# A change to a kernel

A Trainium2 kernel in Tile. Each change is traced through the code before it is run; then its result is given, and at the end why.

## The inputs

From the reference program:

~~~python
D_MODEL = 1024
BATCH = 1
SEQ = 256
DEPTH = 2
GRID_W = 64
CTX_LEN = 256
BRANCH_WIDTH = 512
N_BRANCH = 3
LRU_WIDTH = BRANCH_WIDTH
LRU_BLOCKS = 8
LRU_BLOCK = LRU_WIDTH // LRU_BLOCKS
LRU_C = 8.0
CONV_W = 4
CONV_LEFT = 2
HG_HEADS = 4
HG_DK = 128
HG_DV = BRANCH_WIDTH // HG_HEADS
HG_QK = HG_HEADS * HG_DK
HG_WIDTH = HG_HEADS * HG_DV
HG_CHUNK = 64
NA_HEADS = 8
NA_DH = BRANCH_WIDTH // NA_HEADS
NA_WIDTH = NA_HEADS * NA_DH
WIN_R = 8
WIN_C = 16
ROPE_BASE = 10000.0
MASK_VALUE = -1e30
D_FF = 4 * D_MODEL
EPS = 1e-6
PROJ_SIZES = (LRU_WIDTH, LRU_WIDTH, HG_QK, 2 * HG_QK, HG_WIDTH, HG_WIDTH, 3 * NA_WIDTH, N_BRANCH * D_MODEL)
D_IN = sum(PROJ_SIZES)
kernel_name = 'hybrid_rglru_hgrn2_natten_dit_block'
F32 = jnp.float32
_drawn_inputs = setup_inputs
def setup_inputs(seed: int = 0) -> dict:
    key = jax.random.key(seed)
    ks = jax.random.split(key, 26)
    def nrm(k, shape, s):
        return jax.random.normal(k, shape, F32) * s
    a0 = jax.random.uniform(ks[15], (DEPTH, 2, LRU_WIDTH), F32, 0.9, 0.999)
    root = a0 ** (1.0 / LRU_C)
    lru_lambda = jnp.log(root) - jnp.log1p(-root)
    return {
        'x': nrm(ks[0], (BATCH, SEQ, D_MODEL), 1.0),
        'c': nrm(ks[1], (BATCH, D_MODEL), 1.0),
        'ctx': nrm(ks[2], (BATCH, CTX_LEN, D_MODEL), 1.0),
        'c_ctx': nrm(ks[3], (D_MODEL,), 1.0),
        'ada_w': nrm(ks[4], (DEPTH, D_MODEL, 6 * D_MODEL), 0.5 * D_MODEL ** -0.5),
        'ada_b': nrm(ks[5], (DEPTH, 6 * D_MODEL), 0.02),
        'norm1_g': 1.0 + nrm(ks[6], (DEPTH, D_MODEL), 0.02),
        'norm2_g': 1.0 + nrm(ks[7], (DEPTH, D_MODEL), 0.02),
        'w_in': nrm(ks[8], (DEPTH, D_MODEL, D_IN), D_MODEL ** -0.5),
        'conv_w': nrm(ks[9], (DEPTH, CONV_W, LRU_WIDTH), CONV_W ** -0.5),
        'conv_b': nrm(ks[10], (DEPTH, LRU_WIDTH), 0.02),
        'lru_wa': nrm(ks[11], (DEPTH, 2, LRU_BLOCKS, LRU_BLOCK, LRU_BLOCK), LRU_BLOCK ** -0.5),
        'lru_ba': nrm(ks[12], (DEPTH, 2, LRU_WIDTH), 0.02),
        'lru_wx': nrm(ks[13], (DEPTH, 2, LRU_BLOCKS, LRU_BLOCK, LRU_BLOCK), LRU_BLOCK ** -0.5),
        'lru_bx': nrm(ks[14], (DEPTH, 2, LRU_WIDTH), 0.02),
        'lru_lambda': lru_lambda,
        'hg_lb_logits': nrm(ks[16], (2, DEPTH, HG_QK), 0.1),
        'hg_norm_g': 1.0 + nrm(ks[17], (DEPTH, HG_DV), 0.02),
        'na_q_norm_g': 1.0 + nrm(ks[18], (DEPTH, NA_DH), 0.02),
        'na_k_norm_g': 1.0 + nrm(ks[19], (DEPTH, NA_DH), 0.02),
        'na_rpb': nrm(ks[20], (DEPTH, NA_HEADS, 2 * WIN_R - 1, 2 * WIN_C - 1), 0.1),
        'w_branch': nrm(ks[21], (DEPTH, N_BRANCH, BRANCH_WIDTH, D_MODEL), BRANCH_WIDTH ** -0.5),
        'w_out': nrm(ks[22], (DEPTH, D_MODEL, D_MODEL), D_MODEL ** -0.5),
        'ffn_w1': nrm(ks[23], (DEPTH, D_MODEL, D_FF), D_MODEL ** -0.5),
        'ffn_w2': nrm(ks[24], (DEPTH, D_FF, D_MODEL), D_FF ** -0.5),
    }
def setup_inputs(seed=0):
    import zlib
    import numpy as np
    out = dict(_drawn_inputs(seed))
    spreads = {}
    factors = {'norm1_g': 4.786,
     'norm2_g': 4.712,
     'lru_ba': 30.378,
     'lru_bx': 22.491,
     'hg_lb_logits': 64.0,
     'hg_norm_g': 64.0,
     'na_q_norm_g': 24.288,
     'na_k_norm_g': 23.277,
     'na_rpb': 36.054,
     'conv_b': 2.839}
    for name, (base, spread) in spreads.items():
        noise = np.random.default_rng([zlib.crc32(name.encode()), seed]).standard_normal(out[name].shape)
        drawn = base * np.exp(spread * noise) if base else spread * noise
        out[name] = __import__('jax').numpy.asarray(drawn.astype(out[name].dtype))
    for name, factor in factors.items():
        out[name] = (out[name] * factor).astype(out[name].dtype)
    return out
~~~

## The kernel

This version passes the check below. Parts that the changes do not touch are left out, as marked.

~~~python
from collections import deque
from contextlib import ExitStack
import numpy as np
import concourse.bass as bass
import concourse.tile as tile
from concourse import mybir
from concourse._compat import with_exitstack
F32 = mybir.dt.float32
F32R = mybir.dt.float32r
I32 = mybir.dt.int32
U8 = mybir.dt.uint8
AF = mybir.ActivationFunctionType
ALU = mybir.AluOpType
AX = mybir.AxisListType
P = 128
D = 1024
KD = D // P
TL = 256
T2 = 512
DEPTH = 2
EPS = 1e-6
NPIECE = 148
NLEV = 7
BRANCH_ORDER = (1, 0, 2)
FIRST = {0: ("ff", "fb", "hq"), 1: ("ff", "fb", "ak", "ax")}
MERGE = {
    0: "0ggggggppgpgp 1ggpggpggpggp 2ggpggpggpggp",
    1: "0gggggggg 1gggggggg 0pppp 1pppp 2gggggggg 2pppp",
}
MIX_ORDER = ("ff", "fb", "hq", "tok0", "tok1", "aq", "ak", "og", "ax", "ag")
CAPACITY, LIMIT = 1.7, 3.0
N2, N4 = 25, 13
SPACING = {"H": 2, "A": 3, "L": 3, "N": 1, "X": 2}
PRM = {}
_o = 0
for _n, _w in (
    ("g1", 8), ("g2", 8), ("ada_b", 48), ("conv_w", 16), ("conv_b", 4), ("ba", 8), ("bx", 8),
    ("lam", 8), ("lbl", 16), ("hgg", 1), ("qg", 1), ("kg", 1),
):
    PRM[_n] = (_o, _w)
    _o += _w
NPRM = _o
NMOD = 64
def merge_order(l):
    count = {}
    for part in MERGE[l].split():
        bi = int(part[0])
        for what in part[1:]:
            i = count.get((bi, what), 0)
            count[bi, what] = i + 1
            yield bi, BRANCH_ORDER[bi], {"g": "gate", "p": "proj"}[what], i
def piece_index():
    idx, n = {}, 0
    def add(key):
        nonlocal n
        idx[key] = n
        n += 1
    for j in range(4):
        for nm in MIX_ORDER:
            add((nm, j))
    for _, br, what, i in merge_order(0):
        add((what, br, i))
    for d in range(8):
        add(("out", d))
    for q in range(4):
        for i in range(8):
            add(("f1", q, i))
    for q in range(4):
        for d in range(8):
            add(("f2", q, d))
    assert n == NPIECE
    return idx
PIECE = piece_index()
class Piece:
    def __init__(self, keys, body, pre=None, post=None):
        self.keys, self.body, self.pre, self.post = keys, body, pre, post
class Lanes:
    def __init__(self):
        self.lanes, self.next, self.now, self.load = {}, {}, 0, 0.0
    def start(self, lane, steps):
        self.lanes.setdefault(lane, deque()).append(steps)
        self.next.setdefault(lane, 0)
    def step(self, lane):
        q = self.lanes.get(lane)
        while q:
            try:
                self.load += next(q[0]) or 0.0
                self.next[lane] = self.now + max(SPACING[lane], self.load / CAPACITY + 1)
                return True
            except StopIteration:
                q.popleft()
        return False
    def tick(self):
        self.now += 1
        self.load = max(0.0, self.load - CAPACITY)
        for lane in sorted(self.lanes, key=lambda x: self.next[x]):
            if self.next[lane] <= self.now and (self.load <= LIMIT or lane in "NX") and self.step(lane):
                break
    def flush(self, *lanes):
        for lane in lanes:
            while self.step(lane):
                pass
class State:
    pass
@with_exitstack
def hybrid_kernel(
    ctx: ExitStack, tc: tile.TileContext, xT, cT, wpack, ada0w, adaw, prm, lruw, biasd, consts, cs, gfr, masks, out
):
    nc = tc.nc
    ctx.enter_context(tc.manual_schedule(engines={mybir.EngineType.PE}))
    pool = lambda name, bufs=1, **kw: ctx.enter_context(tc.tile_pool(name=name, bufs=bufs, **kw))
    cpool = pool("const")
    wpool = pool("w")
    big = pool("big")
    ps = pool("ps", space=bass.MemoryType.PSUM)
    PSUM_BUFS = {"acc": 2, "H": 2, "A": 2, "AV": 1, "L": 1}
    wk = pool("work")
    def scr(name):
        return two_k(name)
    def two_k(name, dt=F32):
        return wk.tile([P, T2], dt, tag="t2", name=name, bufs=N2)
    def four_k(name, shape=(2, T2), dt=F32):
        return wk.tile([P] + list(shape), dt, tag="t4", name=name, bufs=N4)
    def psum(tag, name):
        return ps.tile([P, T2], F32, tag=tag, name=name, bufs=PSUM_BUFS[tag])
    turn = [0]
    def acc4(name):
        turn[0] += 1
        return psum(("acc", "H")[turn[0] % 2], name)
    con = cpool.tile([P, 2, P], F32, name="con")
    sel = cpool.tile([P, 2], F32, name="sel")
    cst = cpool.tile([P, 2, 2, 64], F32, name="cst")
    gf = [cpool.tile([P, 4, 64], F32, name=f"gf{l}") for l in range(DEPTH)]
    ctab = cpool.tile([P, 2, 2, 2, 2, 64], F32, name="ctab")
    msk = cpool.tile([P, NLEV, P], U8, name="msk")
    cond = cpool.tile([P, KD, 2], F32, name="cond")
    cs32 = cpool.tile([P, KD, 32], F32, name="cs32")
    epst = cpool.tile([P, 2], F32, name="epst")
    pr = [[cpool.tile([P, n], F32, name=f"prm{l}{n}") for n in (NMOD, NPRM - NMOD)] for l in range(DEPTH)]
    h = big.tile([P, KD, T2], F32, name="h")
    ident, ones = con[:, 0, :], con[:, 1, :]
    lbs, s8, hb, hg4, qg8 = [], [], [], [], []
    def par(l, nm):
        o, w = PRM[nm]
        return pr[l][0][:, o:o + w] if o < NMOD else pr[l][1][:, o - NMOD:o - NMOD + w]
    def arriving(l, key):
        raw = wpool.tile([P, 1024], F32, tag="raw", name="raw", bufs=3)
        nc.sync.dma_start(out=raw, in_=wpack[l * NPIECE + PIECE[key]])
        return raw
    def weights(l, key, raw=None):
        cols = 2 * P if key[0] in ("tok0", "tok1", "proj") else P
        raw = arriving(l, key) if raw is None else raw
        lo = wpool.tile([P, 1024], F32R, tag="wlo", name="wlo", bufs=4)
        hi = wpool.tile([P, 1024], F32R, tag="whi", name="whi", bufs=4)
        split(hi, lo, raw)
        v = lambda t: t.rearrange("p (k c) -> p k c", c=cols)
        return v(hi), v(lo)
    def split(hi, lo, src, scale=None):
        if scale is None:
            nc.scalar.copy(hi, src)
            nc.vector.tensor_tensor(out=lo, in0=src, in1=hi.bitcast(F32), op=ALU.subtract)
        else:
            nc.scalar.mul(hi, src, scale)
            nc.vector.scalar_tensor_tensor(
                out=lo, in0=src, scalar=scale, in1=hi.bitcast(F32), op0=ALU.mult, op1=ALU.subtract
            )
    def mm3(dst, w, x, nk, c0, c1):
        whi, wlo = w
        d = dst[:, c0:c1]
        run = 4 if c1 - c0 <= TL else 2
        for k in range(nk):
            xhi, xlo = (t[:, c0:c1] for t in x(k))
            nc.tensor.matmul(d, lhsT=whi[:, k, :], rhs=xhi, start=(k == 0), stop=False)
            nc.tensor.matmul(d, lhsT=whi[:, k, :], rhs=xlo, start=False, stop=False)
            nc.tensor.matmul(d, lhsT=wlo[:, k, :], rhs=xhi, start=False, stop=(k == nk - 1))
            if k % run == run - 1:
                yield
    def by_k(u):
        return lambda k: (u[0][:, k], u[1][:, k])
    def layer_scalars():
        lg = par(0, "lbl").rearrange("p (d l h) -> p d l h", d=2, l=DEPTH)
        mx = cpool.tile([P, 2, 4], F32, name="lbmx")
        nc.vector.tensor_max(mx, lg[:, :, 0, :], lg[:, :, 1, :])
        e = cpool.tile([P, 2, DEPTH, 4], F32, name="lbe")
        for l in range(DEPTH):
            nc.vector.tensor_sub(e[:, :, l, :], lg[:, :, l, :], mx)
        nc.scalar.activation(e, e, AF.Exp)
        sm = cpool.tile([P, 2, 4], F32, name="lbsm")
        nc.vector.tensor_add(sm, e[:, :, 0, :], e[:, :, 1, :])
        nc.vector.reciprocal(sm, sm)
        for l in range(DEPTH):
            nc.vector.tensor_mul(e[:, :, l, :], e[:, :, l, :], sm)
        cum = cpool.tile([P, 2, 4], F32, name="lbcum")
        for l in range(DEPTH):
            lb = cpool.tile([P, 2, 2, 4], F32, name=f"lb{l}")
            if l == 0:
                nc.vector.tensor_copy(cum, e[:, :, 0, :])
            else:
                nc.vector.tensor_add(cum, cum, e[:, :, l, :])
            nc.vector.tensor_sub(lb[:, 0], cum, e[:, :, 0, :])
            nc.vector.tensor_scalar(out=lb[:, 1], in0=lb[:, 0], scalar1=-0.5, scalar2=0.5, op0=ALU.mult, op1=ALU.add)
            nc.vector.tensor_scalar(out=lb[:, 0], in0=lb[:, 0], scalar1=0.5, scalar2=0.5, op0=ALU.mult, op1=ALU.add)
            lbs.append(lb)
        for l in range(DEPTH):
            lam = par(l, "lam")
            ab = cpool.tile([P, 8], F32, name=f"lab{l}")
            nc.vector.tensor_scalar_mul(ab, lam, -1.0)
            nc.vector.tensor_max(ab, ab, lam)
            y = cpool.tile([P, 8], F32, name=f"ly{l}")
            nc.scalar.activation(y, ab, AF.Exp, scale=-1.0)
            z = cpool.tile([P, 8], F32, name=f"lz{l}")
            nc.vector.tensor_scalar_add(z, y, 2.0)
            nc.vector.reciprocal(z, z)
            nc.vector.tensor_mul(z, z, y)
            z2 = cpool.tile([P, 8], F32, name=f"lz2{l}")
            nc.vector.tensor_mul(z2, z, z)
            q = cpool.tile([P, 8], F32, name=f"lq{l}")
            nc.vector.tensor_scalar(out=q, in0=z2, scalar1=2.0 / 17, scalar2=2.0 / 15, op0=ALU.mult, op1=ALU.add)
            for n in (13, 11, 9, 7, 5, 3, 1):
                nc.vector.tensor_mul(q, q, z2)
                nc.vector.tensor_scalar_add(q, q, 2.0 / n)
            nc.vector.tensor_mul(q, q, z)
            nc.vector.tensor_scalar(out=ab, in0=lam, scalar1=-1.0, scalar2=0.0, op0=ALU.mult, op1=ALU.max)
            nc.vector.tensor_add(q, q, ab)
            s = cpool.tile([P, 2, 8], F32, name=f"s8{l}")
            nc.vector.tensor_scalar_mul(s[:, 0], q, -4.0)
            nc.vector.tensor_scalar_mul(s[:, 1], q, 2.0)
            s8.append(s)
            b = cpool.tile([P, 2, 8], F32, name=f"hb{l}")
            nc.vector.tensor_scalar_mul(b[:, 0], par(l, "ba"), 0.5)
            nc.vector.tensor_scalar_mul(b[:, 1], par(l, "bx"), 0.5)
            hb.append(b)
            g4 = cpool.tile([P, 1], F32, name=f"hg4{l}")
            nc.vector.tensor_scalar_mul(g4, par(l, "hgg"), 0.25)
            hg4.append(g4)
            g8 = cpool.tile([P, 1], F32, name=f"qg8{l}")
            nc.vector.tensor_scalar_mul(g8, par(l, "qg"), 0.125)
            qg8.append(g8)
    def rope_tables(l):
        for qk in range(2):
            for sc in range(2):
                g = gf[l][:, 2 * sc + qk, :]
                for hd in range(2):
                    for tt in range(2):
                        nc.vector.tensor_tensor(out=ctab[:, qk, sc, tt, hd, :], in0=cst[:, sc, tt, :], in1=g, op=ALU.mult)
    mod = [cpool.tile([P, 3, 2, 16], F32, name=f"mod{l}") for l in range(DEPTH)]
    def ada(l, third, ahead):
        while lanes.lanes.get("A") or lanes.lanes.get("L"):
            yield
        pa = psum("AV", f"ada{l}{third}")
        raws = deque()
        for n in range(2 * KD + ahead):
            if n < 2 * KD:
                raw = four_k("araw")
                nc.sync.dma_start(out=raw, in_=adaw[(l * 3 + third - 1) * 2 * KD + n].rearrange("p (a b) -> p a b", a=2))
                raws.append(raw)
            if n >= ahead:
                raw = raws.popleft()
                k = (n - ahead) // 2
                for i in range(2):
                    r0 = 64 * ((n - ahead) % 2) + 32 * i
                    nc.tensor.matmul(pa[r0:r0 + 32, :], lhsT=cs32[:, k, :], rhs=raw[:, i], start=(k == 0), stop=(k == KD - 1))
            yield
        sb = scr("adasb")
        nc.vector.tensor_copy(sb, pa)
        yield
        pt = psum("L", f"adat{l}{third}")
        for m in range(4):
            nc.tensor.transpose(pt[:, m * P:(m + 1) * P], sb[:, m * P:(m + 1) * P], ident)
        src = pt.rearrange("p (m g r) -> p m g r", m=4, g=4)
        bsl = par(l, "ada_b")[:, third * 16:(third + 1) * 16].rearrange("p (g m) -> p m g", m=4)
        for s in range(2):
            dst = mod[l][:, third, s, :].rearrange("p (g m) -> p m g", m=4)
            nc.vector.tensor_tensor(out=dst, in0=src[:, :, :, s], in1=bsl, op=ALU.add)
    def mods(l, section, s):
        return mod[l][:, section // 2, s, (section % 2) * 8:(section % 2) * 8 + 8]
    sacc = [None, None, {}]
    def new_sums():
        t = scr("sums")
        sacc[0], sacc[1] = t[:, :TL], t[:, TL:]
    def square(d, s):
        sl = slice(s * TL, (s + 1) * TL)
        if d == 0:
            nc.scalar.activation(sacc[s], h[:, d, sl], AF.Square)
        else:
            sq = scr("sqt")
            nc.scalar.activation(sq[:, :TL], h[:, d, sl], AF.Square)
            if d < KD - 1:
                nc.vector.tensor_add(sacc[s], sacc[s], sq[:, :TL])
            else:
                sacc[2][s] = sq
    def column_sums(parts, n, tag="A"):
        p_ = psum(tag, "nss")
        for c in range(n):
            for i, t in enumerate(parts):
                nc.tensor.matmul(
                    p_[:, c:c + 1], lhsT=t[:, c * P:(c + 1) * P], rhs=ones[:, 0:1], start=(i == 0), stop=(i == len(parts) - 1)
                )
        return p_
    def column_rstd(p_, n, name):
        t = cpool.tile([P, 3, 4], F32, name=name)
        return small_rstd(p_[:, :n], D, n, [t[:, i, :n] for i in range(3)])
    def spread(r, n, tag="A"):
        p_ = psum(tag, "rst")
        for c in range(n):
            col = r[:, c:c + 1]
            nc.tensor.transpose(
                p_[:, c * P:(c + 1) * P], bass.AP(tensor=col.tensor, offset=col.offset, ap=[list(col.ap[0]), [0, P]]), ident
            )
        return p_
    def new_u():
        return big.tile([P, KD, T2], F32R, tag="xhi", name="xhi"), big.tile([P, KD, T2], F32R, tag="xlo", name="xlo")
    def norm_scale(l, s, nm, sc_section):
        return cpool.tile([P, 8], F32, name=f"A_{nm}{l}{s}")
    def modulated(u, r, a, b, k, s):
        hi, lo = u
        sl = slice(s * TL, (s + 1) * TL)
        t = scr("ut")[:, :TL]
        nc.vector.scalar_tensor_tensor(
            out=t, in0=h[:, k, sl], scalar=a[:, k:k + 1], in1=r[:, :TL], op0=ALU.mult, op1=ALU.mult
        )
        nc.scalar.activation(hi[:, k, sl], t, AF.Identity, bias=b[:, k:k + 1])
        nc.vector.scalar_tensor_tensor(
            out=lo[:, k, sl], in0=t, scalar=b[:, k:k + 1], in1=hi[:, k, sl].bitcast(F32), op0=ALU.add, op1=ALU.subtract
        )
    def normed(u, l, s, nm, sc_section, sh_section, delay):
        for _ in range(delay):
            yield
        p_ = column_sums([sacc[s], sacc[2][s]], 2)
        r = column_rstd(p_, 2, f"r_{nm}{l}{s}")
        a = norm_scale(l, s, nm, sc_section)
        nc.vector.scalar_tensor_tensor(
            out=a, in0=mods(l, sc_section, s), scalar=1.0, in1=par(l, nm), op0=ALU.add, op1=ALU.mult
        )
        yield 0.9
        r = spread(r, 2)
        for k in range(KD):
            modulated(u, r, a, mods(l, sh_section, s), k, s)
    def custom(t, off, dims):
        base = t if isinstance(t, bass.AP) else t[:]
        return bass.AP(tensor=base.tensor, offset=base.offset + off, ap=[list(base.ap[0])] + [list(x) for x in dims])
    def small_rstd(ss, n, rows, temps):
        v, r, t = temps
        nc.vector.tensor_scalar(out=v, in0=ss, scalar1=1.0 / n, scalar2=EPS, op0=ALU.mult, op1=ALU.add)
        nc.vector.tensor_scalar(out=t.bitcast(I32), in0=v.bitcast(I32), scalar1=1, scalar2=None, op0=ALU.logical_shift_right)
        nc.vector.tensor_scalar(
            out=r.bitcast(I32), in0=t.bitcast(I32), scalar1=-1.0, scalar2=float(0x5F3759DF), op0=ALU.mult, op1=ALU.add
        )
        for _ in range(3):
            nc.vector.tensor_mul(t, r, r)
            nc.vector.scalar_tensor_tensor(out=t, in0=t, scalar=-0.5, in1=v, op0=ALU.mult, op1=ALU.mult)
            nc.vector.scalar_tensor_tensor(out=r, in0=t, scalar=1.5, in1=r, op0=ALU.add, op1=ALU.mult)
        return r
    st = State()
    lanes = Lanes()
    def first_half():
        q_ = lanes.lanes["N"]
        while len(q_) > 1 and lanes.step("N"):
            pass
    def hgrn(l, j, TF, Q, vtok, sog, ys):
        Tq = T2 if l == 0 else TL
        ns = Tq // TL
        nt = Tq // P
        KK, QQ, At = four_k("KK"), four_k("QQ"), four_k("At", (4, TL))
        aux = two_k("aux")
        used = [0]
        def room(n):
            used[0] += n
            return aux[:, used[0] - n:used[0]]
        ks = scr("ks")
        nc.scalar.activation(KK, TF, AF.Identity, bias=1.0, scale=-1.0)
        nc.vector.tensor_add(ks[:, :Tq], KK[:, 0, :Tq], KK[:, 1, :Tq])
        diag = custom(At, 0, [[2 * TL, ns], [TL + P, 2], [1, P]])
        off = custom(At, P, [[2 * TL, ns], [TL - P, 2], [1, P]])
        def bc(c):
            return bass.AP(tensor=c.tensor, offset=c.offset, ap=[list(c.ap[0]), [0, ns], [0, 2], [1, P]])
        def v4(p_):
            return p_[:, :Tq].rearrange("p (s a t) -> p s a t", a=2, t=P)
        def mixed(t, hh, c0, n):
            return custom(t, c0, [[2 * hh, n // (2 * hh)], [T2 + hh, 2], [1, hh]])
        def gather_k(lev):
            hh = 1 << lev
            km = scr("km")
            nc.vector.tensor_copy(custom(km, 0, [[2 * hh, Tq // (2 * hh)], [hh, 2], [1, hh]]), mixed(KK, hh, 0, Tq))
            return km
        km = gather_k(0)
        nc.vector.tensor_mul(QQ[:, 0, :Tq], Q[:, :Tq], TF[:, 1, :Tq])
        nc.vector.tensor_mul(QQ[:, 1, :Tq], Q[:, :Tq], TF[:, 0, :Tq])
        yield 2.3 * Tq / T2
        p_ = psum("H", "lv")
        for i in range(nt):
            sl = slice(i * P, (i + 1) * P)
            nc.tensor.matmul(p_[:, sl], lhsT=ks[:, sl], rhs=Q[:, sl], start=True, stop=True)
        nc.vector.tensor_tensor(out=diag, in0=v4(p_), in1=bc(ident), op=ALU.mult)
        yield 0.6 * Tq / T2
        Tt = TF[:]
        width = T2
        for lev in range(8):
            hh = 1 << lev
            p_ = psum("H", "lv")
            if lev < 7:
                for i in range(nt):
                    nc.tensor.matmul(
                        p_[:, i * P:(i + 1) * P], lhsT=km[:, i * P:(i + 1) * P], rhs=mixed(QQ, hh, i * P, P),
                        start=True, stop=True,
                    )
            else:
                for s in range(ns):
                    a, b = s * TL, s * TL + P
                    nc.tensor.matmul(p_[:, a:a + P], lhsT=KK[:, 0, a:a + P], rhs=QQ[:, 1, b:b + P], start=True, stop=True)
                    nc.tensor.matmul(p_[:, b:b + P], lhsT=KK[:, 1, b:b + P], rhs=QQ[:, 0, a:a + P], start=True, stop=True)
            nb = width // 2
            kc0, kn = (0, T2) if lev < 7 else (TL, TL)
            qn = Tq if lev < 7 else TL
            tk = custom(Tt, kc0 // hh + 1, [[2, kn // (2 * hh)], [width - 1, 2], [0, hh]])
            tq = custom(Tt, width + 1, [[2, qn // (2 * hh)], [-width - 1, 2], [0, hh]])
            mk = mixed(KK, hh, kc0, kn)
            nc.vector.tensor_tensor(out=mk, in0=mk, in1=tk, op=ALU.mult)
            if lev < 6:
                km = gather_k(lev + 1)
            mq = mixed(QQ, hh, 0, qn)
            nc.vector.tensor_tensor(out=mq, in0=mq, in1=tq, op=ALU.mult)
            if lev < 7:
                nc.vector.copy_predicated(out=diag, mask=bc(msk[:, lev, :]), data=v4(p_))
                if lev < 2:
                    Tn = scr("Tn")[:, :2 * nb].rearrange("p (d b) -> p d b", d=2)
                else:
                    Tn = room(2 * nb).rearrange("p (d b) -> p d b", d=2)
                v = Tt.rearrange("p d (b two) -> p d b two", two=2)
                nc.vector.tensor_tensor(out=Tn, in0=v[:, :, :, 0], in1=v[:, :, :, 1], op=ALU.mult)
                Tt = Tn
                width = nb
                if lev == 6:
                    km = None
            else:
                nc.vector.tensor_copy(off, v4(p_))
            yield 0.6 + 1.6 * Tq / T2
        p_ = psum("H", "kt")
        for d in range(2):
            for c in range(2):
                c0 = TL + c * P
                nc.tensor.transpose(p_[:, (2 * d + c) * P:(2 * d + c + 1) * P], KK[:, d, c0:c0 + P], ident)
        KT = scr("KT").rearrange("p (a b) -> p a b", b=P)
        nc.scalar.copy(KT, p_.rearrange("p (a b) -> p a b", b=P))
        yield 0.2
        p_ = psum("H", "st")
        for d in range(2):
            for c in range(2):
                nc.tensor.matmul(
                    p_[:, d * P:(d + 1) * P], lhsT=KT[:, 2 * d + c, :], rhs=vtok[:, 2 + c, 0:P],
                    start=(c == 0), stop=(c == 1),
                )
        S0 = room(2 * P).rearrange("p (a b) -> p a b", b=P)
        nc.scalar.copy(S0, p_[:, :TL].rearrange("p (a b) -> p a b", b=P))
        po = psum("H", "po")
        for s in range(ns - 1, -1, -1):
            if s == 0:
                yield 0.2
            for tt in range(2):
                tsl = slice(tt * P, (tt + 1) * P)
                dst = po[:, (2 * s + tt) * P:(2 * s + tt + 1) * P]
                for c in range(2):
                    nc.tensor.matmul(
                        dst, lhsT=At[:, 2 * s + c, tsl], rhs=vtok[:, 2 * s + c, 0:P], start=(c == 0),
                        stop=(c == 1 and s == 1),
                    )
                if s == 0:
                    nc.tensor.matmul(dst, lhsT=QQ[:, 1, tsl], rhs=S0[:, 0, :], start=False, stop=False)
                    nc.tensor.matmul(dst, lhsT=QQ[:, 0, tsl], rhs=S0[:, 1, :], start=False, stop=True)
        ss = aux[:, :4]
        junk = scr("junk")
        for i in range(nt):
            nc.scalar.activation(
                junk[:, i * P:(i + 1) * P], po[:, i * P:(i + 1) * P], AF.Square, scale=0.5, accum_out=ss[:, i:i + 1]
            )
        r = small_rstd(ss[:, :nt], P, nt, [aux[:, 4 * i:4 * i + nt] for i in range(1, 4)])
        on = scr("on")
        for i in range(nt):
            nc.scalar.mul(on[:, i * P:(i + 1) * P], po[:, i * P:(i + 1) * P], r[:, i:i + 1])
        yield 1.6
        p_ = psum("H", "ot")
        for i in range(nt):
            nc.tensor.transpose(p_[:, i * P:(i + 1) * P], on[:, i * P:(i + 1) * P], ident)
        ys[4 + j] = two_k("ys")
        nc.vector.tensor_mul(ys[4 + j][:, :Tq], sog[:, :Tq], p_[:, :Tq])
    def attention(l, j, qf, kf, vtok, bias, ys):
        Tq = T2 if l == 0 else TL
        norm = []
        misc = two_k("misc")
        for i, (f, T) in enumerate(((qf, Tq), (kf, T2))):
            p_ = psum("A", "qkt")
            for c in range(T // P):
                nc.tensor.transpose(p_[:, c * P:(c + 1) * P], f[:, c * P:(c + 1) * P], ident)
            g = T // 64
            sq = scr("sq")
            nc.scalar.activation(sq[:, :T], p_[:, :T], AF.Square)
            small = [misc[:, 32 * i + 8 * c:32 * i + 8 * c + 8] for c in range(4)]
            ss = small[0]
            nc.vector.tensor_reduce(
                out=ss[:, :g], in_=sq[:, :T].rearrange("p (g c) -> p g c", c=64), axis=AX.X, op=ALU.add
            )
            r = small_rstd(ss[:, :g], 64, g, [c[:, :g] for c in small[1:]])
            rb = bass.AP(tensor=r.tensor, offset=r.offset, ap=[list(r.ap[0]), [1, g], [0, 64]])
            nc.vector.tensor_tensor(
                out=f[:, :T].rearrange("p (g c) -> p g c", c=64), in0=p_[:, :T].rearrange("p (g c) -> p g c", c=64),
                in1=rb, op=ALU.mult,
            )
            rot = scr("rot")
            t1, t2 = rot[:, :TL], rot[:, TL:]
            nc.vector.tensor_tensor(out=t1, in0=f[:, :TL], in1=ctab[:, i, 0].rearrange("p a b c -> p (a b c)"), op=ALU.mult)
            sw = custom(f, 16, [[32, 8], [-16, 2], [1, 16]])
            nc.vector.tensor_tensor(
                out=t2.rearrange("p (g h c) -> p g h c", h=2, c=16), in0=sw,
                in1=ctab[:, i, 1].rearrange("p a b (g h c) -> p (a b g) h c", h=2, c=16), op=ALU.mult,
            )
            nc.vector.tensor_add(t1, t1, t2)
            norm.append(t1)
            yield 2.5 + 1.0 * T / T2
        qT = two_k("qT")
        p_ = psum("A", "qT")
        for c in range(Tq // P):
            nc.tensor.transpose(p_[:, c * P:(c + 1) * P], qf[:, c * P:(c + 1) * P], ident)
        nc.scalar.mul(qT[:, :Tq], p_[:, :Tq], qg8[l])
        yield 0.2
        kcT = misc[:, TL:]
        rot = two_k("rotT").rearrange("p (a b) -> p a b", a=2)
        p_ = psum("A", "kT")
        for c in range(2):
            nc.tensor.transpose(p_[:, c * P:(c + 1) * P], norm[1][:, c * P:(c + 1) * P], ident)
        for c in range(2):
            nc.tensor.transpose(p_[:, TL + c * P:TL + (c + 1) * P], kf[:, TL + c * P:TL + (c + 1) * P], ident)
        nc.scalar.copy(rot[:, 1], p_[:, :TL])
        nc.scalar.mul(kcT, p_[:, TL:], par(l, "kg"))
        yield
        p_ = psum("A", "rqT")
        for c in range(2):
            nc.tensor.transpose(p_[:, c * P:(c + 1) * P], norm[0][:, c * P:(c + 1) * P], ident)
        nc.scalar.copy(rot[:, 0], p_[:, :TL])
        yield
        po = psum("AV", "pav")
        def score(hh, qt):
            hs = slice(64 * hh, 64 * hh + 64)
            sc = psum("A", "sc")
            s = two_k("s")
            mx = misc[:, 64 + 8 * (3 * hh + qt):72 + 8 * (3 * hh + qt)]
            if qt < 2:
                qs = slice(qt * P, (qt + 1) * P)
                nc.tensor.matmul(sc[:, :TL], lhsT=rot[hs, 0, qs], rhs=rot[hs, 1, :], start=True, stop=True)
                nc.tensor.matmul(sc[:, TL:], lhsT=qT[hs, qs], rhs=kcT[hs, :], start=True, stop=True)
                nc.vector.tensor_tensor_reduce(
                    out=s[:, :TL], in0=sc[:, :TL], in1=bias[:, 2 * hh + qt, :], scale=1.0, scalar=-3.0e38,
                    op0=ALU.add, op1=ALU.max, accum_out=mx[:, 0:1],
# ... lines 553 to 581 left out
        PT = {}
# ... lines 583 to 596 left out
        def applied(hh, qt):
            hs = slice(64 * hh, 64 * hh + 64)
            vs = slice(P + 64 * hh, P + 64 * hh + 64)
            if qt == 1:
                for c in range(4):
                    nc.tensor.matmul(po[hs, :TL], lhsT=vtok[:, c, vs], rhs=PT[hh][:, c, :], start=(c == 0), stop=(c == 3))
            elif qt == 2:
                for c in range(2):
                    nc.tensor.matmul(
                        po[hs, TL:], lhsT=vtok[:, 2 + c, vs], rhs=PT[hh, 2][:, c, :], start=(c == 0), stop=(c == 1)
                    )
# ... lines 608 to 662 left out
    def fin_forget(l, j, d, TF, p_):
        lb = lbs[l]
        nc.scalar.activation(TF[:, d], p_, AF.Tanh, scale=0.5)
        nc.scalar.activation(TF[:, d], TF[:, d], AF.Identity, bias=lb[:, 0, d, j:j + 1], scale=lb[:, 1, d, j:j + 1])
    def fin_query(Tq, Q, p_):
        nc.scalar.activation(Q[:, :Tq], p_[:, :Tq], AF.Tanh, scale=0.5)
        nc.vector.scalar_tensor_tensor(
            out=Q[:, :Tq], in0=Q[:, :Tq], scalar=1.0, in1=p_[:, :Tq], op0=ALU.add, op1=ALU.mult
        )
    def fin_outgate(l, Tq, sog, p_):
        nc.scalar.activation(sog[:, :Tq], p_[:, :Tq], AF.Tanh, scale=0.5)
        nc.scalar.activation(sog[:, :Tq], sog[:, :Tq], AF.Identity, bias=hg4[l], scale=hg4[l])
    def fin_conv(l, j, xc, p_):
        cw = par(l, "conv_w")[:, 4 * j:4 * j + 4]
        nc.scalar.activation(xc, p_, AF.Identity, bias=par(l, "conv_b")[:, j:j + 1], scale=cw[:, 2:3])
        xv = xc.rearrange("p (s t) -> p s t", s=2)
        pv = p_.rearrange("p (s t) -> p s t", s=2)
        for tap, sh in ((0, -2), (1, -1), (3, 1)):
            a, b = max(0, -sh), TL - max(0, sh)
            nc.vector.scalar_tensor_tensor(
                out=xv[:, :, a:b], in0=pv[:, :, a + sh:b + sh], scalar=cw[:, tap:tap + 1], in1=xv[:, :, a:b],
                op0=ALU.mult, op1=ALU.add,
            )
    def fin_gelu(Tq, ge, p_):
        nc.scalar.activation(ge[:, :Tq], p_[:, :Tq], AF.Square)
        nc.vector.scalar_tensor_tensor(
            out=ge[:, :Tq], in0=ge[:, :Tq], scalar=1.0 / 0.044715, in1=p_[:, :Tq], op0=ALU.add, op1=ALU.mult
        )
        nc.scalar.activation(ge[:, :Tq], ge[:, :Tq], AF.Tanh, scale=0.044715 * float(np.sqrt(2.0 / np.pi)))
        nc.vector.scalar_tensor_tensor(
            out=ge[:, :Tq], in0=ge[:, :Tq], scalar=1.0, in1=p_[:, :Tq], op0=ALU.add, op1=ALU.mult
        )
    def mixer_pieces(l):
        T = T2 if l == 0 else TL
        out_pieces = []
        for j in range(4):
# ... lines 699 to 705 left out
            def opened(nm, m=m, j=j):
# ... lines 707 to 715 left out
                if nm in ("aq", "ak") and not hasattr(m, "bias"):
                    m.bias = four_k("bias", (4, TL))
                    nc.gpsimd.dma_start(out=m.bias, in_=biasd[l, j])
                    m.qf, m.kf = two_k("qf"), two_k("kf")
                if nm == "og" and not hasattr(m, "sog"):
                    m.sog = two_k("sog")
                if nm in ("ax", "ag") and not hasattr(m, "gw"):
                    m.gw = two_k("gw").rearrange("p (a b) -> p a b", b=P)
                    nc.gpsimd.dma_start(out=m.gw, in_=lruw[l, j])
                    m.xc, m.ge = two_k("xc"), two_k("ge")
            def closed(nm, m=m, j=j, lane=lane, chain=chain):
                for ln, needs in lane.items():
                    if nm in needs:
                        needs.discard(nm)
                        if not needs:
                            if ln == "H" and not hasattr(m, "sog"):
                                m.sog = two_k("sog")
                            lanes.start(ln, chain[ln]())
# ... lines 734 to 792 left out
            def simple(nm, opened=opened, closed=closed, fins=fins):
                def body(ws):
                    opened(nm)
                    p_ = psum("acc", "p" + nm)
                    yield from mm3(p_, ws[0], by_k(st.u), KD, 0, T2 if nm in both else T)
                    fins[nm](p_)
                    closed(nm)
                out_pieces.append(Piece([(l, (nm, j))], body))
# ... lines 801 to 810 left out
    def merge_pieces(l):
        T = T2 if l == 0 else TL
# ... lines 813 to 816 left out
        def gate_tile(bi, d):
            if l == 0 and (bi, d) >= (0, 6):
                m.gt[bi, d] = two_k("gt")[:, :T]
            elif d % per == 0:
                t = four_k("gt", (per, T))
                for i in range(per):
                    m.gt[bi, d + i] = t[:, i]
            return m.gt[bi, d]
        def start_ada():
            if l == 0:
                lanes.start("X", ada(0, 1, 1))
                lanes.start("X", ada(0, 2, 1))
        lane_of = {0: "L", 1: "H", 2: "A"}
        def gate_piece(bi, br, d):
            def gate(ws):
                p_ = acc4("pg")
                yield from mm3(p_, ws[0], by_k(st.u), KD, 0, T)
                nc.scalar.activation(gate_tile(bi, d), p_[:, :T], AF.Tanh, scale=0.5)
            out_pieces.append(Piece([(l, ("gate", br, d))], gate))
        def proj_piece(bi, br, dp):
            def pre():
                if dp == 0:
                    lanes.flush(lane_of[br])
                    m.y = []
                    for k in range(4):
                        if k % 2 == 0:
                            yh, yl = four_k("yhi", (2, T), F32R), four_k("ylo", (2, T), F32R)
                        m.y.append((yh[:, k % 2], yl[:, k % 2]))
                        split(*m.y[k], st.ys[4 * br + k][:, :T])
                if bi == 0 and dp == 2:
                    start_ada()
# ... lines 848 to 869 left out
        def pre_out():
            lanes.flush("X")
            st.u2 = new_u()
            new_sums()
        def finished(d, s):
            square(d, s)
        def after(s):
            lanes.start("N", normed(st.u2, l, s, "g2", 4, 3, 2))
        out_pieces += down_pieces(l, "out", (), lambda k: (m.hi[k], m.lo[k]), 2, T, finished, after, pre_out)
        return out_pieces
    def residual(l, p_, d, section, s):
        sl = slice(s * TL, (s + 1) * TL)
        nc.vector.scalar_tensor_tensor(
            out=h[:, d, sl], in0=p_[:, sl], scalar=mods(l, section, s)[:, d:d + 1], in1=h[:, d, sl],
            op0=ALU.mult, op1=ALU.add,
        )
    def down_pieces(l, kind, sub, x, section, T, finished, after, pre=None):
# ... lines 887 to 890 left out
            def body(ws, d=d):
                p_ = acc4("pd")
                yield from mm3(p_, ws[0], x, 8, 0, T)
                for s in range(ns):
                    residual(l, p_, d, section, s)
                    finished(d, s)
                if after is not None and d == 7:
                    after(0)
            out_pieces.append(Piece([(l, (kind,) + sub + (d,))], body, pre if d == 0 else None))
        if split_last:
            def group(ws):
                pp = [acc4("pd") for _ in ws]
                for s in range(ns):
                    for i, (p_, w) in enumerate(zip(pp, ws)):
                        yield from mm3(p_, w, x, 8, s * TL, (s + 1) * TL)
                        residual(l, p_, 4 + i, section, s)
                        finished(4 + i, s)
                    after(s)
            out_pieces.append(Piece([(l, (kind,) + sub + (d,)) for d in range(4, 8)], group))
        return out_pieces
    def ffn_pieces(l):
        T = T2 if l == 0 else TL
# ... lines 913 to 916 left out
        def open_ffn():
            lanes.flush("N")
        def fin(q, i, p_):
            if i % 2 == 0:
                m.two = four_k("hlo", (2, T), F32R)
            m.hid[q, i] = two_k("hhi", F32R)[:, :T], m.two[:, i % 2]
            rl = scr("rl")[:, :T]
            nc.scalar.activation(rl, p_[:, :T], AF.Relu)
            nc.vector.tensor_mul(rl, rl, rl)
            split(*m.hid[q, i], rl)
# ... lines 927 to 930 left out
                def group(ws):
                    pp = [acc4("pf") for _ in ws]
                    for p_, w in zip(pp, ws):
                        yield from mm3(p_, w, by_k(st.u2), KD, 0, TL)
                    lanes.flush("N")
                    for i, (p_, w) in enumerate(zip(pp, ws)):
                        yield from mm3(p_, w, by_k(st.u2), KD, TL, T2)
                        fin(0, i, p_)
                out_pieces.append(Piece([(l, ("f1", 0, i)) for i in range(4)], group, open_first))
            for i in range(i0, 8):
                def body(ws, i=i):
                    p_ = acc4("pf")
                    yield from mm3(p_, ws[0], by_k(st.u2), KD, 0, T)
                    fin(q, i, p_)
                out_pieces.append(Piece([(l, ("f1", q, i))], body, open_ffn if q == 0 and i == 0 else None))
        def open_first():
            first_half()
            for i in range(3):
                lanes.start("X", ada(l + 1, i, 2))
        def done(d, s):
            if last:
                nc.sync.dma_start(out=out[:, d, :], in_=h[:, d, :TL])
            else:
                square(d, s)
        def after(s):
            if not last:
                lanes.start("N", normed(st.u, l + 1, s, "g1", 1, 0, 2))
        def pre_last():
            lanes.flush("X")
            if not last:
                st.u = new_u()
                new_sums()
        def down(q):
            if q < 3:
                return down_pieces(l, "f2", (q,), lambda k: m.hid[q, k], 5, T, lambda d, s: None, None)
            return down_pieces(l, "f2", (q,), lambda k: m.hid[q, k], 5, T, done, after, pre_last)
# ... lines 967 to 972 left out
    def start():
# ... lines 974 to 980 left out
        def load(k):
            if k < KD:
                raws[k] = [four_k("a0", (4, 2 * P)) for _ in range(2)]
                for i in range(2):
                    nc.sync.dma_start(out=raws[k][i], in_=ada0w[k][:, 4 * i:4 * i + 4])
# ... lines 986 to 1000 left out
        sig = cpool.tile([P, KD, 2], F32, name="sigc")
# ... lines 1002 to 1012 left out
        a = cpool.tile([P, 2, 8], F32, name="A_start")
        pt = psum("L", "adat")
        def products(k):
            pa = psum("A", "ada00")
            for i in range(KD):
                r0 = 32 * (i % 4)
                nc.tensor.matmul(
                    pa[r0:r0 + 32, :2 * P], lhsT=cs32[:, i, :], rhs=raws[k][i // 4][:, i % 4, :], start=(i < 4), stop=(i >= 4)
                )
            sbs[k] = scr("sb0")[:, :2 * P]
            nc.vector.tensor_copy(sbs[k], pa[:, :2 * P])
# ... lines 1024 to 1038 left out
        def arrive(k):
            if k == 0:
                products(0)
                r = column_rstd(column_sums([sums, sq], 4, "H"), 4, "r_start")
                products(1)
                p_ = spread(r, 4, "AV")
                st.r = [p_[:, :TL], p_[:, TL:]]
                turned(0)
                for key, raw in zip(todo[:3], first):
                    ready.append(weights(*key, raw))
                pos[0] = 3
                nc.gpsimd.tensor_copy(msk, mskf)
                layer_scalars()
                for l in range(DEPTH):
                    for i in (0, 2):
                        nc.vector.tensor_scalar_mul(gf[l][:, i], gf[l][:, i], 0.125)
            if k + 2 < KD:
                products(k + 2)
                load(k + 3)
            if k + 1 < KD:
                turned(k + 1)
# ... lines 1060 to 1068 left out
    def fetch(n):
        while len(ready) < n and pos[0] < len(todo):
            l, key = todo[pos[0]]
            ready.append(weights(l, key))
            pos[0] += 1
# ... lines 1074 to 1085 left out
def _lay(inputs):
# ... lines 1087 to 1125 left out
    for l in range(DEPTH):
        for nm, v in (
# ... lines 1128 to 1135 left out
            ("qg", np.tile(f["na_q_norm_g"][l], 2).reshape(P, 1)),
            ("kg", np.tile(f["na_k_norm_g"][l], 2).reshape(P, 1)),
# ... lines 1138 to 1179 left out
_ORDER = ["xT", "cT", "wpack", "ada0w", "adaw", "prm", "lruw", "biasd", "consts", "cs", "gfr", "masks"]
def build(nc, arrays):
    args = [
        nc.dram_tensor(f"in_{n}", arrays[n].shape, mybir.dt.from_np(arrays[n].dtype), kind="ExternalInput").ap()
        for n in _ORDER
    ]
    args.append(nc.dram_tensor("out_0", (P, KD, TL), F32, kind="ExternalOutput").ap())
    with tile.TileContext(nc) as tc:
        hybrid_kernel(tc, *args)
def kernel(**inputs):
    import concourse.bacc as bacc
    from concourse.bass_utils import run_bass_kernel_spmd
    arrays = _lay(inputs)
    nc = bacc.Bacc("TRN2", target_bir_lowering=False, num_devices=1)
    build(nc, arrays)
    r = run_bass_kernel_spmd(nc, [{f"in_{n}": arrays[n] for n in _ORDER}], core_ids=[0])
    o = r.results[0]["out_0"]
    return np.ascontiguousarray(o.transpose(2, 1, 0).reshape(1, TL, D))
~~~

## The check

Each version is built for the chip and then run in the instruction-level simulator with its race detector on. The run must end, and the outputs must be finite and agree with the reference within bounds. A version can fail by a data race, a semaphore race, a deadlock, NaN or inf, wrong values, a read of memory that it has not written, or a refusal by the build. The simulator fills memory that was never written with NaN and refuses most reads of bytes that still belong to an earlier tile. Tile gives a tile its slot at its first write; tiles of one tag take their slots in the order in which the code first writes them, while other ready work may be reordered; a deadlock over slots is found when the kernel is built.

## Change 1, to the kernel above

~~~diff
--- before.py
+++ after.py
@@ -28,7 +28,7 @@
     1: "0gggggggg 1gggggggg 0pppp 1pppp 2gggggggg 2pppp",
 }
 MIX_ORDER = ("ff", "fb", "hq", "tok0", "tok1", "aq", "ak", "og", "ax", "ag")
-CAPACITY, LIMIT = 1.7, 3.0
+CAPACITY, LIMIT = 1.4, 2.0
 N2, N4 = 25, 13
 SPACING = {"H": 2, "A": 3, "L": 3, "N": 1, "X": 2}
 PRM = {}
@@ -347,9 +347,9 @@
             out=r.bitcast(I32), in0=t.bitcast(I32), scalar1=-1.0, scalar2=float(0x5F3759DF), op0=ALU.mult, op1=ALU.add
         )
         for _ in range(3):
-            nc.vector.tensor_mul(t, r, r)
-            nc.vector.scalar_tensor_tensor(out=t, in0=t, scalar=-0.5, in1=v, op0=ALU.mult, op1=ALU.mult)
-            nc.vector.scalar_tensor_tensor(out=r, in0=t, scalar=1.5, in1=r, op0=ALU.add, op1=ALU.mult)
+            nc.gpsimd.tensor_mul(t, r, r)
+            nc.gpsimd.scalar_tensor_tensor(out=t, in0=t, scalar=-0.5, in1=v, op0=ALU.mult, op1=ALU.mult)
+            nc.gpsimd.scalar_tensor_tensor(out=r, in0=t, scalar=1.5, in1=r, op0=ALU.add, op1=ALU.mult)
         return r
     st = State()
     lanes = Lanes()
~~~

### Trace

1. The diff in order.
- `CAPACITY, LIMIT` go from 1.7, 3.0 to 1.4, 2.0. This touches the drain and gate in `Lanes.tick` and the spacing in `Lanes.step`, and through them the program order of lane bodies, tags `t2` (25 slots) and `t4` (13), and the PSUM tags.
- In the loop of `small_rstd`, `tensor_mul` and two `scalar_tensor_tensor` calls move from VectorE to GpSimd, three trips each. Buffers are `v`, `r`, `t`; shapes are unchanged.

2. Does GpSimd meet PSUM? `column_rstd` passes `p_[:, :n]`, a PSUM slice, as `ss`. Only `nc.vector.tensor_scalar(out=v, in0=ss, ...)` reads it, and that stays on VectorE. The moved calls name only `v`, `r`, `t`. In `column_rstd` they come from a `cpool` tile `[P, 3, 4]`; in `hgrn` they are `aux[:, 4:8]`, `[8:12]`, `[12:16]` for nt=4; in attention they are slices of `misc`, also `two_k`. All are SBUF, so the PSUM ban is not touched.

3. Are values and dtypes kept? The bit shift and the magic subtraction remain on VectorE through the I32 view. The moved calls see F32 views and immediates -0.5 and 1.5. Trip 0: t=r*r, t=(t*-0.5)*v, r=(t+1.5)*r. Trips 1 and 2 repeat it. Input equals output elementwise in place, with identical patterns, so each element is read before its own write. The arithmetic is unchanged. All operands are full-partition and dense. The Trainium skill does not say that `scalar_tensor_tensor` is barred from GpSimd; it describes ordinary two-input elementwise work there.

4. What orders VectorE to GpSimd and back? `v` and the seed `r` cross to GpSimd, and the final `r` is read by `nc.scalar.mul(on..., r[:, i:i + 1])`, by `rb` in attention, or by the transpose in `spread`. Tile tracks these through tile access history, including the zero-step patterns on `r.tensor`. Between consecutive GpSimd calls each core reads only its own 16 partitions, because every operand spans the same partitions; the cross-core case the Trainium skill warns of in "GPSIMD Engine Reference" does not arise.

5. How does the pacing move? `tick` now removes 1.4. After an H step at l=0 from zero load, load is 0.6+1.6=2.2. Old spacing: max(2, 2.2/1.7+1=2.29), so the third tick. New: 2.2/1.4+1=2.57, also the third tick. After a 3.5 attention step the old value is 3.06 and the new one 3.5, both the fourth tick. With combined load 4, the old wait to reach 3 is one tick; the new wait to reach 2 is two. Lanes slow only under contention.

6. Could a flush spin for ever? `ada` begins with `while lanes.lanes.get("A") or lanes.lanes.get("L"): yield`, and `flush("X")` would loop if those stayed filled. `proj_piece.pre` at `dp == 0` flushes `lane_of[br]`; over `BRANCH_ORDER` (1,0,2) this covers H, L and A, and `step` pops exhausted deques. `pre_out` runs after them, so X can finish. The FFN adas start later with A and L empty. The suspicion closes.

7. Can slower lanes exceed 25 `t2` slots? At l=0, an N=512 piece yields four times; ten pieces give about 40 ticks if `tok` is similar. H costs 2.3+0.6+8*2.2+0.2+0.2+0.2+1.6=22.7. The printed norm steps of attention add 7.0, with further visible small steps. Forty ticks now drain 56 against 68 before. That leaves about 26 for the unseen parts of A and L. In the last chunk `ys` holds up to 12 tiles, and `misc`, `aux`, `qf`, `kf`, `xc`, `ge`, `sog` add to them, so the pool is tight. A backlog would prolong those lives. `opened`, score, `lru` and part of merge are left out, so the live total cannot be formed.

8. Do PSUM tags suffer? Each H body uses its `lv` bank before the yield following it; `po` stays live over one yield, then `ot` takes the second H slot. But `acc4` alternates onto H in merge. A gate piece holds its H bank over ticks, yet its matmuls and activation finish it without needing a lane bank; a lane step taking H during that span, with `po` live, is the old exposure too. `po` plus a gate bank fills two slots, and `ot` could then request a third before the gate reader. However, `on` reads `po` before the `yield 1.6`, so `po` is finished before `ot`. Between the `po` halves there is only `yield 0.2`, with no new H request by the lane. That closes it.

9. Weighing: the GpSimd move is closed by SBUF operands and Tile's dependencies. The riskiest change is the longer life of `t2` tiles; if it fails, a slot cycle at build comes first. The estimated load still fits the drain rate and the merge flushes bound the backlog, so a pass is the likelier forecast.

Verdict before the run: it passes the check (chance of passing: 69 in 100).

### Result

The version was refused by the build.

~~~text
ValueError: I-181: Engine Pool is invalid for TensorScalarPtr instruction. Must be DVE. A scalar_tensor_tensor runs only on the Vector engine (DVE), and the compiler refuses the program. Use nc.vector.scalar_tensor_tensor
  line 1061, in start: arrive(0)
  line 1042, in arrive: r = column_rstd(column_sums([sums, sq], 4, "H"), 4, "r_start")
  line 302, in column_rstd: return small_rstd(p_[:, :n], D, n, [t[:, i, :n] for i in range(3)])
  line 351, in small_rstd: nc.gpsimd.scalar_tensor_tensor(out=t, in0=t, scalar=-0.5, in1=v, op0=ALU.mult, op1=ALU.mult)
~~~

## Trying a fix

The message says that a scalar_tensor_tensor runs only on the Vector engine, and it points at line 351, reached through column_rstd from arrive(0). That is the first of the two `nc.gpsimd.scalar_tensor_tensor` calls that the change put into the loop of `small_rstd`; the next line, `out=r`, has the same fault. Step 3 of the trace took the form to be legal on GpSimd, but two-input elementwise work there does not cover this fused instruction. A repair must take both calls off GpSimd. The factor -0.5 can be folded into `v` once, after the seed has been formed; the middle step is then a plain product and stays on GpSimd. The add of 1.5 and the product go back to VectorE. No other printed line has this slip.

~~~diff
--- before.py
+++ after.py
@@ -347,8 +347,9 @@
             out=r.bitcast(I32), in0=t.bitcast(I32), scalar1=-1.0, scalar2=float(0x5F3759DF), op0=ALU.mult, op1=ALU.add
         )
+        nc.vector.tensor_scalar_mul(v, v, -0.5)
         for _ in range(3):
             nc.gpsimd.tensor_mul(t, r, r)
-            nc.gpsimd.scalar_tensor_tensor(out=t, in0=t, scalar=-0.5, in1=v, op0=ALU.mult, op1=ALU.mult)
-            nc.gpsimd.scalar_tensor_tensor(out=r, in0=t, scalar=1.5, in1=r, op0=ALU.add, op1=ALU.mult)
+            nc.gpsimd.tensor_mul(t, t, v)
+            nc.vector.scalar_tensor_tensor(out=r, in0=t, scalar=1.5, in1=r, op0=ALU.add, op1=ALU.mult)
         return r
     st = State()
~~~

No fused call remains on GpSimd, and both products there are plain two-input F32 work in SBUF. Scaling `v` by -0.5 is exact, so the values keep their rounding, and `v` is only a temporary. Tile orders the three crossings between the engines. No tile is added. The risk left is the pacing of 1.4 and 2.0, which the refusal hid: a longer life of `t2` or `t4` tiles could still close a slot cycle. A pass is likelier. Chance of passing: 77 in 100.

The patched version passed the check.

The run confirms the cause and that the paced, patched kernel passes the check; it was not run on a chip. The patch cures the fault. It gives up the third moved call, which returns to VectorE in all three trips, and adds one VectorE scaling per call. The forecast's "three crossings" is false: a call hands over six times, into and out of GpSimd in each trip.

## Why change 1 failed

The rule comes from the build's message: the fused `scalar_tensor_tensor` is an instruction for VectorE alone, whatever memory its operands lie in and however well its accesses are ordered. Before the change both calls in the loop of `small_rstd` were safe because they were issued on `nc.vector`. A plain `tensor_mul` is not bound by this rule.

On a chip. The build refuses this version, so no program exists and nothing reaches a chip.

The trace in hindsight. Step 3 went wrong. It took a prohibition that it had not found, together with "ordinary two-input elementwise work", as permission for the fused form. That form, with an immediate and two tensor inputs, was never separated from `tensor_mul`. In the printed code every `scalar_tensor_tensor` of the passing kernel is issued on `nc.vector`, while compute on GpSimd appears only as `nc.gpsimd.tensor_copy(msk, mskf)`. That does not prove the rule, but it showed that nothing printed vouched for the new pairing. Step 9 then closed the move on "SBUF operands and Tile's dependencies", which leaves out whether the instruction exists on the engine.

Step 9 also ranked a slot cycle over `t2` first. The patched version keeps `CAPACITY, LIMIT = 1.4, 2.0` and passes, so that suspicion was no fault. Step 7's count of four yields per N=512 piece holds, since at l=0 T is `T2` and `mm3` then yields after every second of eight k. Its H total does not: the printed body has two `yield 0.2`, not three, so the sum is 2.3+0.6+8*2.2+0.2+0.2+1.6=22.5. Step 5 concludes that lanes slow only under contention, which is also false: from zero load, the `yield 1.6` of `hgrn` gives max(2, 1.6/1.7+1=1.94), the second tick, before the change and 1.6/1.4+1=2.14, the third tick, after it. Neither slip bears on the refusal.

To carry over. When a call is moved to another engine, check that this very instruction is legal there, apart from its memories, shapes and ordering; `scalar_tensor_tensor` belongs to the Vector engine alone, while `tensor_mul` built on GpSimd here.
